# A change to a kernel

A Trainium2 kernel in raw Bass. Each change is traced through the code before it is run; then its result is given, and at the end why.

## The inputs

From the reference program:

~~~python
D_MODEL = 1024
BATCH = 1
SEQ = 128
DEPTH = 2
DEC_BATCH = 1
DEC_SEQ = 512
PAST_LEN = 128
GRID_W = 64
HEAD_DIM = 64
Q_BLOCK = 128
EPS = 1e-6
ROPE_THETA = 10000.0
MIX_WIDTH = D_MODEL
N_EVEN = (DEPTH + 1) // 2
N_ODD = DEPTH // 2
POOL_WINDOWS = (2, 4, 8, 16)
POOL_GROUPS = len(POOL_WINDOWS)
POOL_WIDTH = MIX_WIDTH // 4
POOL_GW = POOL_WIDTH // POOL_GROUPS
B_HEADS = (MIX_WIDTH - POOL_WIDTH) // HEAD_DIM
B_KV = B_HEADS // 3
EVEN_SIZES = (POOL_WIDTH, B_HEADS * HEAD_DIM, B_KV * HEAD_DIM, B_KV * HEAD_DIM)
C_HEADS = MIX_WIDTH // 2 // HEAD_DIM
C_KV = C_HEADS // 4
C_WINDOW = 128
D_HEADS = MIX_WIDTH // 2 // HEAD_DIM
NA_ROWS = 8
NA_COLS = 16
ODD_SIZES = (C_HEADS * HEAD_DIM, C_KV * HEAD_DIM, C_KV * HEAD_DIM,
             D_HEADS * HEAD_DIM, D_HEADS * HEAD_DIM, D_HEADS * HEAD_DIM)
D_FF = 2816
CONV_W = 3
kernel_name = 'hybrid_diffusion_prefix_trunk_step'
~~~

The reference program's inputs, by name, type and shape:

~~~text
x_prompt: float32 [1, 128, 1024]
x_sample: float32 [1, 512, 1024]
cache_b_k: float32 [1, 1, 128, 4, 64]
cache_b_v: float32 [1, 1, 128, 4, 64]
cache_c_k: float32 [1, 1, 128, 2, 64]
cache_c_v: float32 [1, 1, 128, 2, 64]
cache_d_k: float32 [1, 1, 128, 8, 64]
cache_d_v: float32 [1, 1, 128, 8, 64]
c: float32 [1, 1024]
c_ctx: float32 [1024]
w_mod: float32 [2, 1024, 6144]
b_mod: float32 [2, 6144]
g_mix_pre: float32 [2, 1024]
g_mix_post: float32 [2, 1024]
g_ffn_pre: float32 [2, 1024]
g_ffn_post: float32 [2, 1024]
w_in_even: float32 [1, 1024, 1536]
w_pool: float32 [1, 4, 64, 64]
pool_scale: float32 [1, 256]
g_q_b: float32 [1, 64]
g_k_b: float32 [1, 64]
w_in_odd: float32 [1, 1024, 2304]
sink_c: float32 [1, 8]
rpb_d: float32 [1, 8, 15, 31]
w_mix_out: float32 [2, 1024, 1024]
w_ffn_in: float32 [2, 1024, 5632]
w_ffn_conv: float32 [2, 3, 5632]
w_ffn_out: float32 [2, 2816, 1024]
~~~

## The kernel

This version passes the check below. Parts that the changes do not touch are left out, as marked.

~~~python
from contextlib import ExitStack
import concourse.bass as bass
from concourse import mybir
from concourse.alu_op_type import AluOpType as ALU
F32 = mybir.dt.float32
F32R = mybir.dt.float32r
ACT = mybir.ActivationFunctionType
AX = mybir.AxisListType
P = 128
D = 1024
KD = D // P
NS = 512
NP = 128
NT = NS + NP
HT = NT // 2
DH = 64
SCALE = DH ** -0.5
# ... lines 18 to 27 left out
CTX0, PR0 = NS, NS + NP
POOL_STEPS = 18
RPB = 15 * 64
UNITS = {}
NU = 0
for _l, _in in ((0, 12), (1, 18)):
    for _kind, _count in (("in", _in), ("mix", 8), ("fin0", 22), ("fout0", 8), ("fin1", 22), ("fout1", 8)):
        UNITS[(_l, _kind)] = (NU, _count)
# ... lines 36 to 42 stand in the diff
        self.kind, self.pair, self.half = kind, step // JOBS, step % 2
        self.t = step % JOBS // 2
        self.prompt = self.t == 4
        near = (max(self.t - 1, 0), min(self.t + 1, 3)) if kind == "C" else (0, 3)
# ... lines 47 to 66 stand in the diff
    def mask_from(self):
        return {0: P, 1: 0, 2: 0, 3: 4 * P, 4: 3 * P}[self.t]
def kchunks(phase):
    return FH if phase[1].startswith("fout") else KD
def program(nc, a, o):
    with ExitStack() as ctx:
# ... lines 73 to 75 left out
        def sb(name, shape, dt=F32):
            n = 4
            for s in shape[1:]:
                n *= s
            t = at(name, shape, dt, place[0])
            place[0] += (n + 31) // 32 * 32
            return t
        def sem(name):
            return ctx.enter_context(nc.semaphore(name))
# ... lines 85 to 88 left out
        wlo = sb("wlo", [P, 2, SLOT], F32R)
        region_h = place[0]
        hh = sb("hh", [P, KD, NT], F32R)
        hl = sb("hl", [P, KD, NT], F32R)
# ... lines 93 to 99 stand in the diff
        maskd = sb("maskd", [P, 64])
        ident = sb("ident", [P, P])
        onesd = sb("onesd", [P, P])
        onesh = sb("onesh", [P, P])
        wpool = sb("wpool", [P, 2, P])
# ... lines 105 to 110 stand in the diff
        coef = sb("coef", [P, 2, 2, 4, KD])
        small = sb("small", [P, 2 + 2 + 8])
        pscale = small[:, 0:2]
        gqk = small[:, 2:4]
        sink = small[:, 4:12]
        stat8 = sb("stat8", [P, 7, 2])
        assert place[0] <= 229368, place[0]
        pos = [region_h]
        def over(name, shape, dt=F32):
            n = 4
            for s in shape[1:]:
                n *= s
# ... lines 123 to 134 stand in the diff
        assert pos[0] <= region_f + 2 * FH * NT * 4
        osb = y[:, :, :].rearrange("p k n -> p (k n)").rearrange("p (t d) -> p t d", t=5)
        yf = y[:, :, :].rearrange("p k n -> p (k n)")
        def ring(base, n, width, where=work):
            return [where[:, base + i * width:base + (i + 1) * width] for i in range(n)]
# ... lines 140 to 146 left out
        sg = work[:, 2 * UW + 2 * CW:2 * UW + 3 * CW]
        fft = work[:, 2 * UW + 3 * CW:2 * UW + 3 * CW + NT]
        mraw = [work[:, i * 1024:(i + 1) * 1024] for i in range(4)]
        apad = ring(0, 2, AW)
# ... lines 151 to 157 stand in the diff
        fsh = yf[:, 2560:3072]
        ft1 = yf[:, 3072:3584]
        ft2 = yf[:, 3584:4096]
        fqn = yf[:, 4096:4608]
        ps = ctx.enter_context(nc.psum_tensor("ps", [P, 8, 512], F32))
        psf = ps[:, :, :].rearrange("p b n -> p (b n)")
        bankA = [ps[:, 0, 0:HT], ps[:, 2, 0:HT]]
        bankB = [ps[:, 1, 0:HT], ps[:, 3, 0:HT]]
        latent = [ps[:, 0, :], ps[:, 2, :]]
# ... lines 167 to 171 left out
        s_unit = sem("unit_multiplied")
        s_fa = sem("first_half_read")
        s_fb = sem("second_half_read")
# ... lines 175 to 178 left out
        s_x = sem("x_loaded")
        s_azero = sem("pool_pads_zeroed")
# ... lines 181 to 187 stand in the diff
        s_stat = sem("square_summed")
        s_std = sem("deviation_ready")
        s_rec = sem("reciprocal_ready")
        s_t = sem("normed_ready")
        s_tu = sem("normed_used")
        s_hh = sem("h_hi")
        s_hl = sem("h_lo")
# ... lines 195 to 200 left out
        s_fn = sem("head_normed")
        s_fsh = sem("rope_swapped")
# ... lines 203 to 208 stand in the diff
        s_mx = sem("max_ready")
        s_neg = sem("neg_max_ready")
        s_es = sem("sink_exp")
        s_p = sem("exp_ready")
        s_pt = sem("probs_turned")
        s_pta = sem("turned_latent_copied")
# ... lines 215 to 233 left out
        s_outx = sem("x_stored")
        block = ctx.enter_context(nc.Block())
# ... lines 236 to 242 stand in the diff
        def chunk(t, k):
# ... lines 244 to 249 stand in the diff
        SEG = ((0, 0, NS), (1, NS, NT))
        def norm_index(layer, which):
            return 4 * layer + which
        @block.sync
        def _(sp):
            w8, w11 = a["w8"], a["w11"]
            def load(src, s, width):
                return sp.dma_start(raw[:, s, 0:width], src.rearrange("a p n -> (a p) n")).then_inc(s_raw[s], 16)
            sp.dma_start(cvec[:, :], a["cvec"]).then_inc(s_cvec, 16)
            for s in range(4):
                sp.dma_start(mraw[s], a["wmod"][s]).then_inc(s_mraw[s], 16)
            for s in range(2):
                load(w8[s:s + 1], s, KD * P)
# ... lines 263 to 269 stand in the diff
            base = {8: 0, FH: 0}
            for kk, n in RUNS:
                src = w8 if kk == 8 else w11
                first = 1 if u == 0 else 0
                with sp.Fori(first, n // 2) as h:
                    for s in range(2):
                        sp.wait_ge(s_lo, 2 * h + (u + s - 1))
# ... lines 277 to 284 left out
        def _(act):
# ... lines 286 to 289 left out
            def pairs(phase, evac, skip_first=0):
                u0, n = UNITS[phase]
                nxt = PHASES.index(phase) + 1
                kk = kchunks(phase)
# ... lines 294 to 322 left out
            def pre_norm(layer, which):
# ... lines 324 to 327 left out
                with act.Fori(0, KD // 2) as h:
                    for s in range(2):
                        act.wait_ge(s_t, 2 * h + (8 * n + s + 1))
                        act.wait_ge(s_hl, 2 * h + (hidx + s + 1))
                        for st, f, t in SEG:
                            last = nc.scalar.activation(
                                hf[s][:, f:t], tn[s][:, f:t], ACT.Identity,
                                scale=coef[:, layer, st, which, bass.ds(2 * h + s, 1)],
                                bias=mod_col(layer, part, st)[:, bass.ds(2 * h + s, 1)])
# ... lines 337 to 339 left out
            def post_norm(layer, which, squares):
                n = norm_index(layer, which)
                deviation(n)
                if squares:
                    with act.Fori(0, 4) as h:
                        for s in range(2):
                            act.wait_ge(s_tu, 2 * h + (8 * n + s + 3))
                            square(2 * h + s, n + 1, chunk(x, 2 * h + s), s)
            for name, dst in CONSTS:
                act.dma_start(dst, a[name]).then_inc(s_const, 16)
            act.dma_start(qk[:, 6:8, CTX0:PR0], a["kctx0"]).then_inc(s_ctx, 16)
# ... lines 351 to 359 stand in the diff
                    square(2 * h + s, 0, chunk(x, 2 * h + s), s)
            act.wait_ge(s_coef, 16)
            pre_norm(0, 0)
            def unit_pair(pair, dsts, k2=KD):
                for s in range(2):
                    act.wait_ge(s_unit, 2 * pair + (s + 3))
                    hi(s, k2, pair + 1)
                    copy_a(dsts[s], s)
            def value_pair(pair, col):
                act.wait_ge(s_unit, 2 * pair + 4)
# ... lines 370 to 377 left out
            with act.Fori(0, 4) as h:
                for s in range(2):
                    c = 2 * h + s
                    act.wait_ge(s_fa, c + 5)
                    act.wait_ge(s_fb, c + 5)
                    act.wait_ge(s_fst, c + 1)
                    qc = qk[:, bass.ds(c, 1), :].rearrange("p a n -> p (a n)")
                    nc.scalar.activation(fsq[s][:, 0:NS], qc[:, 0:NS], ACT.Square).then_inc(s_fsq, 1)
                    nc.scalar.activation(fsq[s][:, NS:NT], qc[:, PR0:PR0 + NP], ACT.Square).then_inc(s_fsq, 1)
                    act.wait_ge(s_fst, c + 3)
                    act.wait_ge(s_frec, c + 1)
# ... lines 389 to 398 stand in the diff
                            jv = nj * it + (jb + step)
                            s = step % 2
                            act.wait_ge(s_neg, jv + 1)
                            act.wait_ge(s_pt, jv + 1)
                            act.wait_ge(s_rinv, jv + 1)
                            if kind == "C":
# ... lines 405 to 413 stand in the diff
                            jv = nj * it + (jb + step - 1)
                            if not job.prompt:
                                act.wait_ge(s_pt, jv + 3)
                                act.wait_ge(s_o, jv + 1)
                                nc.scalar.activation(pts[:, (step - 1) % 2, job.lo:NS], ps[:, 4, job.lo:NS],
                                                     ACT.Copy).then_inc(s_pta, 1)
# ... lines 420 to 499 left out
        def _(dve):
# ... lines 501 to 539 left out
            def pre_norm(layer, which):
# ... lines 541 to 543 left out
                with dve.Fori(0, KD // 2) as h:
                    for s in range(2):
                        dve.wait_ge(s_hh, 2 * h + (hidx + s + 1))
                        V.tensor_tensor(chunk(hl, 2 * h + s), hf[s], chunk(hh, 2 * h + s).bitcast(F32),
                                        ALU.subtract).then_inc(s_hl, 1)
            def post_norm(layer, which):
                n = norm_index(layer, which)
                reciprocal(n)
                with dve.Fori(0, KD // 2) as h:
                    for s in range(2):
                        dve.wait_ge(s_t, 2 * h + (8 * n + s + 1))
                        for st, f, t in SEG:
                            xs = part(x, 2 * h + s, f, t - f)
                            last = V.scalar_tensor_tensor(
# ... lines 558 to 566 stand in the diff
                                ALU.add).then_inc(s_modb, 1)
            dve.wait_ge(s_modb, 2)
            for layer in range(2):
                for st in range(2):
                    for w in range(4):
                        m = mod_col(layer, (1, 2, 4, 5)[w], st)
                        V.scalar_tensor_tensor(out=coef[:, layer, st, w, :], in0=m, scalar=1.0 if w % 2 == 0 else 0.0,
                                               in1=gains[:, layer, w, :], op0=ALU.add, op1=ALU.mult).then_inc(s_coef, 1)
# ... lines 575 to 596 left out
            def rope(c, r):
# ... lines 598 to 601 left out
                V.stream_shuffle(fsh, fqn, [i ^ 1 for i in range(32)]).then_inc(s_fsh, 1)
                V.tensor_tensor(ft2, fqn, cos[:, :], ALU.mult).then_inc(s_ft2, 1)
                dve.wait_ge(s_ft1, r + 1)
                dve.wait_ge(s_ft2, r + 1)
                V.tensor_tensor(q, ft1, ft2, ALU.add).then_inc(s_fro, 1)
            with dve.Fori(0, 6) as c:
                head_norm(c, gqk[:, 0:1])
                rope(c, c)
            with dve.Fori(6, 8) as c:
# ... lines 611 to 622 stand in the diff
                            s = step % 2
# ... lines 624 to 638 stand in the diff
                                                sink[:, bass.ds(2 * it + (job.pair + 4 * job.half), 1)], -1.0,
                                                ALU.max, ALU.mult).then_inc(s_neg, 1)
                            else:
                                if job.scaled:
# ... lines 643 to 656 stand in the diff
                        if 1 <= step <= nj:
                            job = Job(kind, step - 1)
                            s = (step - 1) % 2
                            jv = nj * it + (jb + step - 1)
                            dve.wait_ge(s_p, jv + 3)
                            dve.wait_ge(s_oe, jv + 1)
                            total = stat8[:, 3, s:s + 1]
                            if kind == "C":
                                V.tensor_tensor(stat8[:, 4, s:s + 1], total, stat8[:, 2, s:s + 1],
                                                ALU.add).then_inc(s_den, 1)
# ... lines 667 to 672 left out
                        if step >= 2:
                            job = Job(kind, step - 2)
                            s = step % 2
                            jv = nj * it + (jb + step - 2)
# ... lines 677 to 778 left out
        def _(pool):
            G = nc.gpsimd
            def scale_rows(n, src):
                pool.wait_ge(s_rec, n + 1)
                with pool.Fori(0, KD // 2) as h:
                    for s in range(2):
                        pool.wait_ge(s_tu, 2 * h + (8 * n + s + 1))
                        G.tensor_tensor(tn[s], chunk(src, 2 * h + s), rec, ALU.mult).then_inc(s_t, 1)
            def rope_sin(n, r0):
# ... lines 788 to 812 stand in the diff
            for c in range(2):
                pool.dma_start(icnt[c], a["icnt"][c]).then_inc(s_icnt, 16)
# ... lines 815 to 820 left out
            for c in range(2):
# ... lines 822 to 832 left out
                for f, src, n in ((0, PAD, NS), (NS, AP0, NP)):
                    for rows, t in ((slice(0, 64), t0), (slice(64, P), t1)):
                        step(G.tensor_tensor(icnt[c][rows, f:f + n], t[rows, src:src + n], icnt[c][rows, f:f + n],
                                             ALU.mult))
# ... lines 837 to 842 stand in the diff
            pool.wait_ge(s_fa, 12 + 2)
            pool.wait_ge(s_fb, 12 + 2)
# ... lines 845 to 853 stand in the diff
            scale_rows(4, x)
            pool.wait_ge(s_unit, UNITS[(1, "in")][0] + 2)
            pool.dma_start(qk[:, 8:13, CTX0:PR0], a["kctx1"]).then_inc(s_ctx1, 16)
            pool.dma_start(v[:, 4, :], a["vctx1"]).then_inc(s_ctx1, 16)
            pool.wait_ge(s_hl, 24 + 2)
            def load_bias(e, head):
                pool.dma_start(erow[e], a["rpb"][head]).then_inc(s_eload[e], 16)
            def mask_bias(e, n):
                pool.wait_ge(s_eload[e], 16 * n)
                r = erow[e].rearrange("p (r c) -> p r c", c=64)
# ... lines 864 to 869 stand in the diff
            pool.wait_ge(s_fa, u1 + 2)
            pool.wait_ge(s_fb, u1 + 2)
            pool.wait_ge(s_ctx1, 32)
# ... lines 873 to 884 stand in the diff
            for i in range(2):
                pool.wait_ge(s_neg, JOBS * (10 + i + 1))
# ... lines 887 to 892 stand in the diff
            scale_rows(6, x)
            scale_rows(7, y)
# ... lines 895 to 901 stand in the diff
                pe.sem_inc(s, credit)
            def unit(s, u, kk, hi, lo):
                pe.wait_ge(s_lo, u + 1)
                pe.wait_ge(s_fa, u + 1)
                pe.wait_ge(s_fb, u + 1)
                for k in range(kk):
                    for n, (w, h) in enumerate(((whi, hi), (whi, lo), (wlo, hi))):
                        st, sp_ = k == 0 and n == 0, k == kk - 1 and n == 2
                        T.matmul(bankA[s], slot(w, s, k), h[:, k, 0:HT], start=st, stop=sp_)
                        last = T.matmul(bankB[s], slot(w, s, k), h[:, k, HT:NT], start=st, stop=sp_)
                last.then_inc(s_unit, 1)
            def unit_v(s, u):
# ... lines 914 to 916 left out
                for t in range(5):
                    out = latent[s][:, t * P:(t + 1) * P] if t < 4 else context[s]
                    for k in range(KD):
                        for n, (w, h) in enumerate(((whi, hh), (whi, hl), (wlo, hh))):
                            last = T.matmul(out, h[:, k, t * P:(t + 1) * P], slot(w, s, k),
                                            start=k == 0 and n == 0, stop=k == KD - 1 and n == 2)
                last.then_inc(s_unit, 1)
            def pair_v(u):
# ... lines 925 to 927 left out
                for t in range(5):
                    out = ps[:, t // 2, t % 2 * 2 * P:(t % 2 + 1) * 2 * P].rearrange("p (a n) -> p a n", a=2)
                    for k in range(KD):
                        for n, (w, h) in enumerate(((whi, hh), (whi, hl), (wlo, hh))):
                            last = T.matmul(out, h[:, k, t * P:(t + 1) * P], w[:, :, k * P:(k + 1) * P],
                                            start=k == 0 and n == 0, stop=k == KD - 1 and n == 2)
                last.then_inc(s_unit, 2)
            def dense(s, u):
                unit(s, u, KD, hh, hl)
            def stat(n, k, s):
                first, last = (k == 0, k == KD - 1) if isinstance(k, int) else (False, False)
                if first and n:
                    pe.wait_ge(s_std, 2 * n)
# ... lines 941 to 955 stand in the diff
                with pe.Fori(0, n) as h:
                    for s in range(2):
                        dense(s, 2 * h + (u0 + s))
            pe.wait_ge(s_hl, 8 + 2)
            dense_pairs(0, 5)
            pair_v(10)
            with pe.Fori(0, 4) as h:
                for s in range(2):
                    c = 2 * h + s
                    pe.wait_ge(s_fsq, 2 * c + 2)
                    pe.wait_ge(s_fstd, 2 * c + 2)
# ... lines 967 to 976 stand in the diff
                            job = Job(kind, step + 1)
# ... lines 978 to 994 stand in the diff
                            jv = nj * it + (jb + step)
# ... lines 996 to 1002 stand in the diff
                        if step >= 1:
                            job = Job(kind, step - 1)
                            s = (step - 1) % 2
# ... lines 1006 to 1012 stand in the diff
                                last = T.matmul(ps[:, 6 + s, 0:DH], pts[:, s, c:c + P],
                                                v[:, t, bass.ds(job.v_col(it), DH)], start=i == 0,
                                                stop=i == len(keys) - 1)
                            last.then_inc(s_o, 1)
            attention("B")
            def turn(n, e0, otl0, chunk0):
                for c in range(n):
# ... lines 1020 to 1022 left out
                    for t in range(5):
                        out = latent[s][:, t * P:(t + 1) * P] if t < 4 else context[s]
                        last = T.transpose(out, osb[:, t, c * P:(c + 1) * P], ident[:, :])
# ... lines 1026 to 1033 left out
            def y_units(phase, n):
                u0, _ = UNITS[phase]
# ... lines 1036 to 1089 left out
def kernel(x_prompt, x_sample, cache_b_k, cache_b_v, cache_c_k, cache_c_v, cache_d_k, cache_d_v,
# ... lines 1091 to 1102 left out
    def units(w):
        k, n = w.shape
        return w.reshape(k // P, P, n // P, P).transpose(2, 1, 0, 3).reshape(n // P, P, k)
# ... lines 1106 to 1114 left out
    qc, kc, vc, qd, kd, vd = (w[:, i:j] for i, j in ((0, 512), (512, 640), (640, 768), (768, 1280), (1280, 1792),
                                                     (1792, 2304)))
    qc = qc.reshape(D, 8, DH)[:, [0, 4, 1, 5, 2, 6, 3, 7]].reshape(D, 512)
# ... lines 1118 to 1135 left out
    before, after, zero = np.where(j >= i, 0.0, low), np.where(j <= i, 0.0, low), np.zeros((P, P))
# ... lines 1137 to 1146 left out
    half = np.arange(P) // 64
# ... lines 1148 to 1161 left out
    tokens = np.concatenate([x_sample[0], x_prompt[0]], axis=0)
    odd_k = np.concatenate([cache_d_k[0, 0].reshape(NP, 512), cache_c_k[0, 0].reshape(NP, 128)], axis=1)
    odd_v = np.concatenate([cache_c_v[0, 0].reshape(NP, 128), cache_d_v[0, 0].reshape(NP, 512)], axis=1)
# ... lines 1165 to 1171 stand in the diff
        "kctx0": feature_major(cache_b_k[0, 0].reshape(NP, 256)), "vctx0": cache_b_v[0, 0].reshape(NP, 256),
        "kctx1": feature_major(odd_k), "vctx1": odd_v, "rpb": rpb_rows,
        "cos": cos_t, "sin": sin_t, "maskc": maskc_t, "maskd": maskd_t, "icnt": counts, "ident": np.eye(P),
# ... lines 1175 to 1186 left out
    k0, v0 = token_major(r["out_k0"]), r["out_v0"]
# ... lines 1188 to 1192 left out
~~~

## The check

Each version is built for the chip and then run in the instruction-level simulator with its race detector on. The run must end, and the outputs must be finite and agree with the reference within bounds. A version can fail by a data race, a semaphore race, a deadlock, NaN or inf, wrong values, a read of memory that it has not written, or a refusal by the build. The simulator fills memory that was never written with NaN and refuses most reads of bytes that still belong to an earlier tile.

## Change 1, to the kernel above

~~~diff
--- before.py
+++ after.py
@@ -36,7 +36,7 @@
         NU += _count
 PHASES = list(UNITS)
 RUNS = [(8, 42), (FH, 8), (8, 22), (FH, 8), (8, 48), (FH, 8), (8, 22), (FH, 8)]
-GROUPS = {"B": (0, 2, 3, 1), "C": (6, 2, 2, 1), "D": (10, 2, 2, 2)}
+GROUPS = {"B": (0, 3, 4), "C": (6, 2, 54), "D": (10, 2, 86)}
 JOBS = 10
 class Job:
     def __init__(self, kind, step):
@@ -47,20 +47,20 @@
         self.tiles = [] if self.prompt else list(range(near[0], near[1] + 1))
         self.lo = NS - P * len(self.tiles)
         self.scaled = kind == "C" or (kind == "D" and not self.prompt)
-        self.rows = slice(DH * self.half, DH * self.half + DH)
+        self.split = kind != "C" and not self.prompt
         self.q0 = P * self.t
         self.vctx = 5 if self.prompt else 4
         self.kctx = PR0 if self.prompt else CTX0
         self.latent = 8 * self.pair + min(step % JOBS, 8)
     def head_col(self, it):
         if self.kind == "B":
-            return DH * 6 * it + DH * (self.pair + 3 * self.half)
+            return DH * it + DH * (6 * self.pair + 3 * self.half)
         if self.kind == "C":
             return DH * 2 * it + DH * (self.pair + 4 * self.half)
         return 4 * DH * it + (512 + DH * (2 * self.pair + self.half))
     def v_col(self, it):
         if self.kind == "B":
-            return P * it + DH * self.half
+            return 0 * it + P * self.pair + DH * self.half
         if self.kind == "C":
             return DH * self.half
         return 4 * DH * it + (P + DH * (2 * self.pair + self.half))
@@ -93,7 +93,7 @@
         region_f = place[0]
         ffh = sb("ffh", [P, FH, NT], F32R)
         ffl = sb("ffl", [P, FH, NT], F32R)
-        work = sb("work", [P, 5120])
+        work = sb("work", [P, 5248])
         cos = sb("cos", [P, NS])
         sin = sb("sin", [P, NS])
         maskc = sb("maskc", [P, 7 * P])
@@ -105,6 +105,8 @@
         wconv = sb("wconv", [P, 88, 3])
         cvec = sb("cvec", [P, 2 * KD])
         csilu = sb("csilu", [P, 2 * KD])
+        cst = sb("cst", [P, KD, 4], F32R)
+        sel = sb("sel", [4, 2])
         bmod = sb("bmod", [P, 96])
         mod = sb("mod", [P, 2, 96, ])
         gains = sb("gains", [P, 2, 4, KD])
@@ -123,12 +125,15 @@
             t = at(name, shape, dt, pos[0])
             pos[0] += n
             return t
-        qs = over("qs", [P, 3, NT])
-        ks = over("ks", [P, 2, 6 * P])
-        ssb = over("ssb", [P, 2, NT])
+        qh = over("qh", [P, 2, 2, NT], F32R)
+        ql = over("ql", [P, 2, 2, NT], F32R)
+        kh = over("kh", [P, 2, 6 * P], F32R)
+        kl = over("kl", [P, 2, 6 * P], F32R)
         pb = over("pb", [P, 2, NT])
-        pts = over("pts", [P, 2, NT])
         assert pos[0] <= region_f
+        pos[0] = region_h
+        mh = over("mh", [P, 2, 1024], F32R)
+        ml = over("ml", [P, 2, 1024], F32R)
         pos[0] = region_f
         qk = over("qk", [P, 13, 6 * P])
         v = over("v", [P, 6, NT])
@@ -151,7 +156,9 @@
         ptmp = ring(2 * AW, 2, AW)
         pfo = [work[:, i * AW:i * AW + NT] for i in range(2)]
         icnt = ring(4 * AW, 2, NT)
-        erow = [work[:, i * 1024:i * 1024 + RPB] for i in range(4)]
+        erow = ring(0, 4, RPB)
+        pts = work[:, 3968:5248].rearrange("p (s n) -> p s n", s=2)
+        mrow = [yf[0:4, i * 512:(i + 1) * 512] for i in range(2)]
         fsq = [yf[:, i * NT:(i + 1) * NT] for i in range(2)]
         fstd = yf[:, 1280:1920]
         frec = yf[:, 1920:2560]
@@ -181,7 +188,13 @@
         s_uzero = sem("conv_pads_zeroed")
         s_csilu = sem("c_activated")
         s_mraw = [sem(f"mod_weights_loaded_{i}") for i in range(4)]
+        s_cst = sem("c_split")
+        s_mhi = sem("mod_weights_hi")
+        s_mlo = sem("mod_weights_lo")
         s_mod = sem("mod_multiplied")
+        s_mblk = sem("mod_block_done")
+        s_mrow = sem("mod_rows_copied")
+        s_mt = sem("mod_rows_turned")
         s_modb = sem("mod_biased")
         s_coef = sem("coefficients_ready")
         s_sq = sem("square_ready")
@@ -203,6 +216,7 @@
         s_ft1 = sem("rope_sin_part")
         s_ft2 = sem("rope_cos_part")
         s_fro = sem("rope_done")
+        s_qzero = sem("staged_q_zeroed")
         s_stage = sem("pair_staged")
         s_sc = sem("scores_ready")
         s_ss = sem("scores_scaled")
@@ -236,7 +250,7 @@
         def slot(t, s, k):
             return t[:, s, k * P:(k + 1) * P]
         CONSTS = [("cos", cos[:, :]), ("sin", sin[:, :]), ("maskc", maskc[:, :]), ("maskd", maskd[:, :]),
-                  ("ident", ident[:, :]), ("onesd", onesd[:, :]), ("onesh", onesh[:, :]), ("wpool", wpool[:, :, :]),
+                  ("ident", ident[:, :]), ("onesd", onesd[:, :]), ("onesh", onesh[:, :]), ("wpool", wpool[:, :, :]), ("sel", sel[:, :]),
                   ("wconv", wconv[:, :, :]), ("bmod", bmod[:, :]), ("gains", gains[:, :, :, :]),
                   ("small", small[:, :])]
         n_const = len(CONSTS)
@@ -244,6 +258,10 @@
             return t[:, bass.ds(k, 1), :].rearrange("p a n -> p (a n)")
         def part(t, k, f, n):
             return t[:, bass.ds(k, 1), f:f + n].rearrange("p a n -> p (a n)")
+        def scores_of(job, s):
+            if job.split:
+                return ps[:, 2 * s:2 * s + 2, 0:HT]
+            return psf[:, 1024 * s + job.lo:1024 * s + NT]
         def mod_col(layer, part, stream):
             c = 48 * layer + 8 * part
             return mod[:, stream, c:c + KD]
@@ -263,7 +281,7 @@
             sp.dma_start(x[:, :, :].rearrange("p k n -> p (k n)"), a["x"]).then_inc(s_x, 16)
             with sp.Fori(1, 24) as it:
                 for s in range(4):
-                    sp.wait_ge(s_mod, 4 * it + s + 1)
+                    sp.wait_ge(s_mlo, 4 * it + s - 3)
                     sp.dma_start(mraw[s], a["wmod"][bass.ds(4 * it + s, 1)].rearrange("a p n -> (a p) n")
                                  ).then_inc(s_mraw[s], 16)
             u = 0
@@ -351,9 +369,17 @@
             act.dma_start(v[:, 4, 0:2 * P], a["vctx0"]).then_inc(s_ctx, 16)
             act.wait_ge(s_cvec, 16)
             nc.scalar.activation(csilu[:, :], cvec[:, :], ACT.Silu).then_inc(s_csilu, 1)
+            act.wait_ge(s_csilu, 1)
+            nc.scalar.activation(cst[:, :, 0:2], csilu[:, :].rearrange("p (k s) -> p k s", s=2),
+                                 ACT.Copy).then_inc(s_cst, 1)
+            with act.Fori(0, 24) as b:
+                for s in range(4):
+                    act.wait_ge(s_mraw[s], 16 * b + 16)
+                    act.wait_ge(s_mod, 4 * b + s + 1)
+                    nc.scalar.activation(mh[:, s % 2, :], mraw[s], ACT.Copy).then_inc(s_mhi, 1)
             for s in range(2):
                 hi(s, KD, 0)
-            act.wait_ge(s_mod, 96 + 4)
+            act.wait_ge(s_mlo, 96)
             act.wait_ge(s_x, 16)
             with act.Fori(0, 4) as h:
                 for s in range(2):
@@ -389,10 +415,9 @@
                     nc.scalar.activation(fstd[:, 0:HT], statA, ACT.Sqrt, bias=EPS).then_inc(s_fstd, 1)
                     nc.scalar.activation(fstd[:, HT:NT], statB, ACT.Sqrt, bias=EPS).then_inc(s_fstd, 1)
             def attention(kind):
-                g0, its, npair, nk = GROUPS[kind]
+                g0, its, _ = GROUPS[kind]
+                nj, jb = 2 * JOBS, JOBS * g0
                 with act.Fori(0, its) as it:
-                    nj = JOBS * npair
-                    jb = JOBS * g0
                     for step in range(nj + 1):
                         if step < nj:
                             job = Job(kind, step)
@@ -405,9 +430,12 @@
                                 act.nop(nofuse=True)
                                 nc.scalar.activation(stat8[:, 2, s:s + 1], sink[:, bass.ds(2 * it + (job.pair + 4 * job.half), 1)], ACT.Exp,
                                                      bias=stat8[:, 1, s:s + 1]).then_inc(s_es, 1)
-                            src, sc = (ssb[:, s, job.lo:NT], 1.0) if job.scaled else (
-                                psf[:, 1024 * s + job.lo:1024 * s + NT], SCALE)
-                            nc.scalar.activation(pb[:, s, job.lo:NT], src, ACT.Exp, bias=stat8[:, 1, s:s + 1],
+                            dst = pb[:, s, job.lo:NT]
+                            src, sc = (dst, 1.0) if job.scaled else (scores_of(job, s), SCALE)
+                            if job.split:
+                                dst = dst.rearrange("p (b n) -> p b n", b=2)
+                                src = src if not job.scaled else dst
+                            nc.scalar.activation(dst, src, ACT.Exp, bias=stat8[:, 1, s:s + 1],
                                                  scale=sc, accum_out=stat8[:, 3, s:s + 1]).then_inc(s_p, 1)
                         if step >= 1:
                             job = Job(kind, step - 1)
@@ -558,9 +586,20 @@
                                 out=xs, in0=tn[s][:, f:t], scalar=coef[:, layer, st, which, bass.ds(2 * h + s, 1)],
                                 in1=xs, op0=ALU.mult, op1=ALU.add)
                         last.then_inc(s_tu, 1)
+            dve.wait_ge(s_cst, 1)
+            V.tensor_tensor(cst[:, :, 2:4], csilu[:, :].rearrange("p (k s) -> p k s", s=2), cst[:, :, 0:2].bitcast(F32),
+                            ALU.subtract).then_inc(s_cst, 1)
+            with dve.Fori(0, 12) as h:
+                for b in range(2):
+                    for s in range(4):
+                        dve.wait_ge(s_mhi, 8 * h + 4 * b + s + 1)
+                        V.tensor_tensor(ml[:, s % 2, :], mraw[s], mh[:, s % 2, :].bitcast(F32),
+                                        ALU.subtract).then_inc(s_mlo, 1)
+                    dve.wait_ge(s_mblk, 2 * h + b + 1)
+                    V.tensor_copy(mrow[b], ps[0:4, 5 + b, :]).then_inc(s_mrow, 1)
             for s in range(2):
                 lo(s, KD, s)
-            dve.wait_ge(s_mod, 96 + 4)
+            dve.wait_ge(s_mt, 24)
             dve.wait_ge(s_const, 16 * n_const)
             for st in range(2):
                 V.tensor_tensor(mod[:, st, :], ps[:, 4, 0:192].rearrange("p (c s) -> p s c", s=2)[:, st, :], bmod[:, :],
@@ -611,12 +650,9 @@
                 head_norm(c, gqk[:, 1:2])
                 rope(c, c)
             def attention(kind):
-                g0, its, npair, nk = GROUPS[kind]
-                nj, jb = JOBS * npair, JOBS * g0
-                lat = 8 * npair
+                g0, its, _ = GROUPS[kind]
+                nj, jb = 2 * JOBS, JOBS * g0
                 with dve.Fori(0, its) as it:
-                    ss0 = {"B": None, "C": nj * it, "D": 2 * lat * it + 2 * 20}[kind]
-                    mx = 0
                     for step in range(nj + 2):
                         if step < nj:
                             job = Job(kind, step)
@@ -624,15 +660,18 @@
                             jv = nj * it + (jb + step)
                             dve.wait_ge(s_sc, jv + 31)
                             dve.wait_ge(s_p, jv + 1)
-                            scores = psf[:, 1024 * s + job.lo:1024 * s + NT]
+                            if job.scaled:
+                                dve.wait_ge(s_pt, jv + 1)
+                            scores = scores_of(job, s)
+                            sbuf = pb[:, s, job.lo:NT]
                             negm = stat8[:, 1, s:s + 1]
                             if kind == "C":
                                 m0 = job.mask_from()
-                                V.scalar_tensor_tensor(out=ssb[:, s, job.lo:NT], in0=scores, scalar=SCALE,
+                                V.scalar_tensor_tensor(out=sbuf, in0=scores, scalar=SCALE,
                                                        in1=maskc[:, m0:m0 + NT - job.lo], op0=ALU.mult,
                                                        op1=ALU.add).then_inc(s_ss, 1)
                                 dve.wait_ge(s_ss, nj * it + (step + 1))
-                                V.tensor_reduce(stat8[:, 0, s:s + 1], ssb[:, s, job.lo:NT], AX.X,
+                                V.tensor_reduce(stat8[:, 0, s:s + 1], sbuf, AX.X,
                                                 ALU.max).then_inc(s_mx, 1)
                                 dve.wait_ge(s_mx, jv + 1)
                                 V.tensor_scalar(negm, stat8[:, 0, s:s + 1],
@@ -643,14 +682,16 @@
                                     e = 2 * job.pair + job.half
                                     dve.wait_ge(s_e, 4 * it + (e + 1))
                                     r0 = (7 - 2 * job.t) * 64
-                                    V.scalar_tensor_tensor(out=ssb[:, s, 0:NS], in0=psf[:, 1024 * s:1024 * s + NS],
-                                                           scalar=SCALE, in1=erow[e][:, r0:r0 + NS], op0=ALU.mult,
-                                                           op1=ALU.add).then_inc(s_ss, 1)
-                                    V.tensor_scalar(ssb[:, s, NS:NT], psf[:, 1024 * s + NS:1024 * s + NT], SCALE,
-                                                    None, ALU.mult).then_inc(s_ss, 1)
-                                    dve.wait_ge(s_ss, 2 * lat * it + (40 + 2 * job.latent + 2))
-                                    scores = ssb[:, s, :]
-                                V.tensor_reduce(stat8[:, 0, s:s + 1], scores, AX.X, ALU.max).then_inc(s_mx, 1)
+                                    for b, f, n in ((0, 0, HT), (1, HT, NS - HT)):
+                                        V.scalar_tensor_tensor(out=pb[:, s, f:f + n], in0=ps[:, 2 * s + b, 0:n],
+                                                               scalar=SCALE, in1=erow[e][:, r0 + f:r0 + f + n],
+                                                               op0=ALU.mult, op1=ALU.add)
+                                    V.tensor_scalar(pb[:, s, NS:NT], ps[:, 2 * s + 1, NS - HT:HT], SCALE, None,
+                                                    ALU.mult).then_inc(s_ss, 1)
+                                    dve.wait_ge(s_ss, 16 * it + (40 + job.latent + 1))
+                                    scores = sbuf
+                                V.tensor_reduce(stat8[:, 0, s:s + 1], scores, AX.XY if job.split and not job.scaled
+                                                else AX.X, ALU.max).then_inc(s_mx, 1)
                                 dve.wait_ge(s_mx, jv + 1)
                                 V.tensor_scalar(negm, stat8[:, 0, s:s + 1], -1.0 if job.scaled else -SCALE, None,
                                                 ALU.mult).then_inc(s_neg, 1)
@@ -788,25 +829,38 @@
                 with pool.Fori(r0, r0 + n) as r:
                     pool.wait_ge(s_fsh, r + 1)
                     G.tensor_tensor(ft1, fsh, sin[:, :], ALU.mult).then_inc(s_ft1, 1)
+            def clear_q(n):
+                for q in (qh, ql):
+                    G.memset(q[DH:P, :, 0, :].bitcast(F32), 0.0).then_inc(s_qzero, 1)
+                    G.memset(q[0:DH, :, 1, :].bitcast(F32), 0.0).then_inc(s_qzero, 1)
+                pool.wait_ge(s_qzero, 4 * n)
+            def stage_k(slot_, chunk_, before):
+                G.tensor_copy(kh[:, slot_, :], chunk(qk, chunk_)).then_inc(s_stage, 1)
+                pool.wait_ge(s_stage, before + 1)
+                G.tensor_tensor(kl[:, slot_, :], chunk(qk, chunk_), kh[:, slot_, :].bitcast(F32),
+                                ALU.subtract).then_inc(s_stage, 1)
             def stage(kind, it, i):
-                g0, its, npair, nk = GROUPS[kind]
-                g = npair * it + (g0 + i)
-                qc = {"B": 3 * it + i, "C": 2 * it + i, "D": 2 * it + (4 + i)}[kind]
-                kc = {"B": it + 6, "C": 12, "D": 2 * it + (8 + i)}[kind]
-                back = i if (kind == "B" and i == 0) else npair
-                if kind == "B" and i == 0:
-                    pool.wait_ge(s_sc, JOBS * 3 * it + 30)
-                else:
-                    pool.wait_ge(s_sc, JOBS * npair * it + (JOBS * (g0 + i - npair + 1) + 30))
-                for f, src, w in ((0, 0, NS), (NS, PR0, NP)):
-                    last = G.tensor_copy(qs[:, i, f:f + w], part(qk, qc, src, w))
-                    if f == 0:
-                        last.then_inc(s_stage, 1)
-                if (kind == "B" and i == 0) or kind == "D":
-                    last.then_inc(s_stage, 1)
-                    G.tensor_copy(ks[:, i if kind == "D" else 0, :], chunk(qk, kc)).then_inc(s_stage, 1)
-                else:
-                    last.then_inc(s_stage, 2)
+                g0, _, st0 = GROUPS[kind]
+                copies = 10 if kind == "D" else 8
+                before = 2 * copies * it + (st0 + copies * i)
+                qc = {"B": it + 3 * i, "C": 2 * it + i, "D": 2 * it + (4 + i)}[kind]
+                pool.wait_ge(s_sc, 2 * JOBS * it + (JOBS * (g0 + i - 1) + 30))
+                if kind == "D":
+                    pool.wait_ge(s_stage, before)
+                    stage_k(i, 2 * it + (8 + i), before)
+                    before = before + 2
+                    pool.wait_ge(s_stage, before)
+                pieces = [(slice(DH * half, DH * half + DH), half, f, src, w)
+                          for half in range(2) for f, src, w in ((0, 0, NS), (NS, PR0, NP))]
+                for rows, half, f, src, w in pieces:
+                    G.tensor_copy(qh[rows, i, half, f:f + w], qk[rows, bass.ds(qc, 1), src:src + w].rearrange(
+                        "p a n -> p (a n)")).then_inc(s_stage, 1)
+                pool.wait_ge(s_stage, before + 4)
+                pool.nop(nofuse=True)
+                for rows, half, f, src, w in pieces:
+                    G.tensor_tensor(ql[rows, i, half, f:f + w], qk[rows, bass.ds(qc, 1), src:src + w].rearrange(
+                        "p a n -> p (a n)"), qh[rows, i, half, f:f + w].bitcast(F32),
+                        ALU.subtract).then_inc(s_stage, 1)
             scale_rows(0, x)
             pool.wait_ge(s_hl, 8 + 2)
             G.memset(work[:, 0:2 * AW], 0.0).then_inc(s_azero, 1)
@@ -837,6 +891,8 @@
                     step(G.tensor_tensor(icnt[c][:, f:f + n], icnt[c][:, f:f + n], apad[c][:, src:src + n],
                                          ALU.subtract))
             assert steps[0] == POOL_STEPS
+            pool.wait_ge(s_unit, 12 + 2)
+            clear_q(1)
             rope_sin(8, 0)
             pool.wait_ge(s_fro, 8 + 1)
             pool.wait_ge(s_fn, 16)
@@ -845,9 +901,13 @@
             pool.wait_ge(s_ctx, 32)
             pool.dma_start(o["k0"], qk[:, 6:8, PR0:PR0 + NP]).then_inc(s_out, 16)
             pool.dma_start(o["v0"], v[:, 5, 0:2 * P]).then_inc(s_out, 16)
-            with pool.Fori(0, 2) as it:
-                for i in range(3):
+            for i in range(2):
+                stage_k(i, 6 + i, 2 * i)
+            pool.wait_ge(s_stage, 4)
+            with pool.Fori(0, 3) as it:
+                for i in range(2):
                     stage("B", it, i)
+            pool.wait_ge(s_stage, 52)
             scale_rows(1, y)
             scale_rows(2, x)
             scale_rows(3, y)
@@ -864,6 +924,8 @@
                 G.tensor_tensor(r, r, maskd[:, :].unsqueeze(1).to_broadcast([P, 15, 64]), ALU.add).then_inc(s_e, 1)
             for e in range(4):
                 load_bias(e, e)
+            pool.wait_ge(s_unit, UNITS[(1, "mix")][0] + 2)
+            clear_q(2)
             rope_sin(5, 8)
             u1 = UNITS[(1, "mix")][0]
             pool.wait_ge(s_fro, 13 + 1)
@@ -873,12 +935,14 @@
             pool.dma_start(o["k1"], qk[:, 8:13, PR0:PR0 + NP]).then_inc(s_out, 16)
             pool.dma_start(o["v1"], v[:, 5, :]).then_inc(s_out, 16)
             pool.wait_ge(s_sc, JOBS * 6 + 30)
-            G.tensor_copy(ks[:, 0, :], qk[:, 12, :]).then_inc(s_stage, 1)
-            for e in range(4):
-                mask_bias(e, 1)
+            stage_k(0, 12, 52)
+            pool.wait_ge(s_stage, 54)
             with pool.Fori(0, 2) as it:
                 for i in range(2):
                     stage("C", it, i)
+            pool.wait_ge(s_stage, 86)
+            for e in range(4):
+                mask_bias(e, 1)
             pool.wait_ge(s_sc, JOBS * 10 + 30)
             for i in range(2):
                 stage("D", 0, i)
@@ -887,6 +951,7 @@
                 for half in range(2):
                     load_bias(2 * i + half, 4 + 2 * i + half)
                 stage("D", 1, i)
+                pool.wait_ge(s_stage, 86 + 10 * (3 + i))
                 for half in range(2):
                     mask_bias(2 * i + half, 2)
             scale_rows(5, y)
@@ -895,7 +960,7 @@
         @block.tensor
         def _(pe):
             T = nc.tensor
-            for s, credit in ((s_unit, 2), (s_fa, 2), (s_fb, 2), (s_mod, 4), (s_stat, 2), (s_tu, 2), (s_hl, 2),
+            for s, credit in ((s_unit, 2), (s_fa, 2), (s_fb, 2), (s_mod, 2), (s_stat, 2), (s_tu, 2), (s_hl, 2),
                               (s_fst, 2), (s_fstd, 2), (s_frec, 1), (s_fro, 1), (s_sc, 30), (s_p, 2), (s_pt, 2),
                               (s_pta, 1), (s_ptb, 1), (s_o, 2), (s_rinv, 2), (s_oe, 2), (s_cv, 2), (s_sg, 1),
                               (s_ffm, 1), (s_ffl, 1)):
@@ -941,15 +1006,28 @@
                 pe.wait_ge(s_sq, k + (8 * n + 1))
                 T.matmul(statA, onesd[:, :], sq[s][:, 0:HT], start=first, stop=last)
                 T.matmul(statB, onesd[:, :], sq[s][:, HT:NT], start=first, stop=last).then_inc(s_stat, 1)
-            pe.wait_ge(s_csilu, 1)
-            with pe.Fori(0, 24) as it:
-                for s in range(4):
-                    pe.wait_ge(s_mraw[s], 16 * it + 16)
-                    for k in range(KD):
-                        last = T.matmul(ps[:, 4, bass.ds(8 * it + 2 * s, 2)], mraw[s][:, k * P:(k + 1) * P],
-                                        csilu[:, 2 * k:2 * k + 2], start=k == 0, stop=k == KD - 1)
-                    last.then_inc(s_mod, 1)
+            pe.wait_ge(s_cst, 2)
             pe.wait_ge(s_const, 16 * n_const)
+            with pe.Fori(0, 12) as h:
+                for b in range(2):
+                    for s in range(4):
+                        pe.wait_ge(s_mlo, 8 * h + 4 * b + s + 1)
+                        for kk in range(2):
+                            k = 2 * s + kk
+                            T.matmul(ps[0:4, 5 + b, :], cst[:, k, :], mh[:, s % 2, kk * 512:(kk + 1) * 512],
+                                     start=k == 0, stop=False)
+                            last = T.matmul(ps[0:4, 5 + b, :], cst[:, k, :], ml[:, s % 2, kk * 512:(kk + 1) * 512],
+                                            start=False, stop=k == KD - 1)
+                        if s < 3:
+                            last.then_inc(s_mod, 1)
+                    last.then_inc(s_mblk, 1)
+                    pe.wait_ge(s_mrow, 2 * h + b + 1)
+                    for j in range(4):
+                        last = T.matmul(ps[:, 4, bass.ds(16 * h + (8 * b + 2 * j), 2)], mrow[b][:, j * P:(j + 1) * P],
+                                        sel[:, :], start=True, stop=True)
+                        if j == 0:
+                            last.then_inc(s_mod, 1)
+                    last.then_inc(s_mt, 1)
             for k in range(KD):
                 stat(0, k, k % 2)
             def dense_pairs(u0, n):
@@ -967,10 +1045,9 @@
                     T.matmul(statA, onesh[:, :], fsq[s][:, 0:HT], start=True, stop=True)
                     T.matmul(statB, onesh[:, :], fsq[s][:, HT:NT], start=True, stop=True).then_inc(s_fst, 1)
             def attention(kind):
-                g0, its, npair, nk = GROUPS[kind]
-                nj, jb = JOBS * npair, JOBS * g0
-                lat = 8 * npair
-                st0 = {"B": 0, "C": 18 + 1, "D": 18 + 1 + 12}[kind]
+                g0, its, st0 = GROUPS[kind]
+                nj, jb = 2 * JOBS, JOBS * g0
+                copies = 10 if kind == "D" else 8
                 with pe.Fori(0, its) as it:
                     for step in range(-1, nj + 1):
                         if step + 1 < nj:
@@ -978,17 +1055,21 @@
                             s = (step + 1) % 2
                             jv = nj * it + (jb + step + 1)
                             if (step + 1) % JOBS == 0:
-                                pe.wait_ge(s_stage, 3 * npair * it + (st0 + 3 * job.pair + 3))
+                                pe.wait_ge(s_stage, 2 * copies * it + (st0 + copies * (job.pair + 1)))
                             pe.wait_ge(s_p, jv + 1)
-                            kslot = job.pair if kind == "D" else 0
-                            q = qs[job.rows, job.pair, job.q0:job.q0 + P]
-                            if not job.prompt:
-                                k0 = job.tiles[0] * P
-                                T.matmul(psf[:, 1024 * s + job.lo:1024 * s + NS], q,
-                                         ks[job.rows, kslot, k0:k0 + NS - job.lo], start=True, stop=True)
-                            T.matmul(psf[:, 1024 * s + NS:1024 * s + NT], q,
-                                     ks[job.rows, kslot, job.kctx:job.kctx + P], start=True, stop=True
-                                     ).then_inc(s_sc, 1)
+                            kslot = 0 if kind == "C" else job.pair
+                            if job.split:
+                                runs = [(ps[:, 2 * s, 0:HT], 0, HT), (ps[:, 2 * s + 1, 0:HT], HT, HT)]
+                            else:
+                                runs = [(psf[:, 1024 * s + NS:1024 * s + NT], job.kctx, P)]
+                                if not job.prompt:
+                                    runs.append((psf[:, 1024 * s + job.lo:1024 * s + NS], job.tiles[0] * P,
+                                                 NS - job.lo))
+                            for n, (q, k) in enumerate(((qh, kh), (qh, kl), (ql, kh))):
+                                for out, k0, w in runs:
+                                    last = T.matmul(out, q[:, job.pair, job.half, job.q0:job.q0 + P],
+                                                    k[:, kslot, k0:k0 + w], start=n == 0, stop=n == 2)
+                            last.then_inc(s_sc, 1)
                         if 0 <= step < nj:
                             job = Job(kind, step)
                             s = step % 2
@@ -996,7 +1077,7 @@
                             pe.wait_ge(s_p, jv + 3)
                             pe.wait_ge(s_ptb, jv + 1)
                             if not job.prompt:
-                                pe.wait_ge(s_pta, lat * it + (8 * g0 + job.latent + 1))
+                                pe.wait_ge(s_pta, 16 * it + (8 * g0 + job.latent + 1))
                                 for c in range(job.lo, NS, P):
                                     T.transpose(ps[:, 4, c:c + P], pb[:, s, c:c + P], ident[:, :])
                             T.transpose(ps[:, 5, 0:P], pb[:, s, NS:NT], ident[:, :]).then_inc(s_pt, 1)
@@ -1006,7 +1087,7 @@
                             jv = nj * it + (jb + step - 1)
                             pe.wait_ge(s_ptb, jv + 2)
                             if not job.prompt:
-                                pe.wait_ge(s_pta, lat * it + (8 * g0 + job.latent + 2))
+                                pe.wait_ge(s_pta, 16 * it + (8 * g0 + job.latent + 2))
                             pe.wait_ge(s_oe, jv + 1)
                             keys = [(job.lo + P * i, t) for i, t in enumerate(job.tiles)] + [(NS, job.vctx)]
                             for i, (c, t) in enumerate(keys):
@@ -1165,7 +1246,8 @@
     arrays = {
         "x": feature_major(tokens).reshape(P, KD * NT),
         "w8": np.concatenate(w8, axis=0), "w11": np.concatenate(w11, axis=0),
-        "wmod": np.concatenate([units(w_mod[0]), units(w_mod[1])], axis=0),
+        "wmod": w_mod.reshape(2, 4, 2, P, 12, 512).transpose(0, 4, 1, 3, 2, 5).reshape(96, P, 1024),
+        "sel": np.array([[1, 0], [0, 1], [1, 0], [0, 1]]),
         "bmod": np.concatenate([cols(b_mod[0]), cols(b_mod[1])], axis=1),
         "cvec": np.stack([cols(c[0]), cols(c_ctx)], axis=2).reshape(P, 2 * KD),
         "gains": gains_in, "small": small_in, "wpool": wp, "wconv": np.concatenate(conv, axis=1),
~~~

### Trace

1. Hunks in order.
- `GROUPS`, `Job`: two pairs per trip for every kind, `rows` replaced by `split`, B columns remapped.
- Buffers: `work` 5120→5248, new `cst`, `sel`; `qs/ks/ssb` replaced by `qh/ql/kh/kl`; `mh/ml` over `region_h`; `pts` and `erow` in `work`; `mrow` in `yf`.
- Semaphores: `s_cst`, `s_mhi`, `s_mlo`, `s_mblk`, `s_mrow`, `s_mt`, `s_qzero`.
- SP, ACT, DVE, PE: modulation becomes a split product through banks 5, 6 and then 4.
- ACT, DVE, PE: split scores in banks 2s and 2s+1; scaled scores go straight to `pb`.
- Pool: `clear_q`, `stage_k`, `stage`, moved `mask_bias`. Host: `wmod` relaid, `sel` added.

2. Space. `qh`, `ql` take 10240 bytes each, `kh`, `kl` 6144 each, `pb` 5120: 37888, against 2·8·640·4 = 40960 of `hh` and `hl`. `mh` and `ml` take 16384. The whole grows by 512 + 128 + 32 = 672 bytes per partition; the total cannot be formed exactly, and the growth is small.

3. Does `pts` at 3968:5248 meet a live tenant of `work`? `erow` now ends at 4·960 = 3840. `icnt` is `ring(4 * AW, 2, NT)`, and AW's definition is left out. With 16 pad columns per stream AW is 672 and `icnt` ends at 2688 + 1280 = 3968 exactly. That fits the chosen base, though the deciding line is unseen. `mraw[3]` runs to 4096, but its last readers finish before `s_mlo` 96, long before attention.

4. Modulation data. `wmod.reshape(2, 4, 2, P, 12, 512).transpose(0, 4, 1, 3, 2, 5)` gives record 4·block+s, partition, kk, column. PE uses k = 2s+kk, which matches. `cst[:, k, :]` holds hi in columns 0:2 and lo in 2:4, so `ps[0:4, 5 + b, :]` has four rows. `sel` adds rows 0+2 and 1+3. Output column 16h+8b+2j is 2·(4·block+j): block 0 starts at 0, block 23 (h=11, b=1) ends at 191, as the later `(c s)` view of 192 reads.

5. Modulation slots. `s_mod` has credit 2 and ACT needs 4b+s+1. Slab 0 needs 1, slab 2 needs 3, hence slab 0 multiplied; slot s%2 is then free. Slab 5 needs 6, hence four increments, the fourth from the j==0 `sel` matmul of block 0. Can that stall? PE there waits `s_mrow` 1; DVE gives it after slab 3's `s_mlo` and `s_mblk` 1, neither of which needs slab 5. DVE's `ml` write follows `s_mhi`, which follows the same ACT wait, so PE has left that `ml` slot too. Slab 95 needs 96 of the 2+92 plus later counts: increments through slab 93 give 96. No cycle.

6. Reuse of `mraw`, `mrow` and the banks. SP at it=1, s=0 waits `s_mlo` 1; at it=23, s=3 it waits 92, the previous tenant of slot 3. DVE's subtract follows ACT's copy through `s_mhi`, so both readers are gone. DVE rewrites `mrow[b]` after `s_mblk` 2h+b+1, set by a matmul issued after the old `sel` matmuls; the Trainium skill's TensorE page says matmuls complete in program order. PE rewrites bank 5+b only after an earlier `s_mrow`. DVE reads bank 4 after `s_mt` 24. `start=True` in bank 4 clears bits and not data, so earlier columns survive, as the PSUM page states.

7. First readers. `cst` 0:2 is written by ACT after `s_csilu`, 2:4 by DVE after `s_cst` 1, and PE waits 2. `sel` joins `CONSTS`, and PE's `s_const` wait now precedes the first mod matmul. `hh` is overwritten only after `s_coef`, which follows `s_mt`.

8. Stage counts. Two `stage_k` calls give 4. B's six stages give 8 each: 52. One `stage_k` gives 54; C's four stages give 86; D's four give 10 each: 126. PE waits for B first at 4+8 = 12, for it=2, pair 1 at 32+4+16 = 52; D last at 20+86+20 = 126. Pool's `86 + 10 * (3 + i)` gives 116 and 126, exact totals.

9. Pool hazards. The GPSIMD page warns that consecutive Pool instructions do not order the cores. `kl` follows a wait on before+1; `ql` follows before+4, which requires all four copies and everything counted earlier. `clear_q(1)` waits for 4 zeroings, `clear_q(2)` for 8. Each first waits for the last input unit: `12 + 2`, and the mix base plus 2 in layer 1, so `hh` and `hl` are read. Slot reuse for group g waits 10(g−1)+30: groups 0 to g−2 scored.

10. B mapping. Chunk it+3·pair holds heads 6·pair+it+3·half, formerly chunk 3·it+i with head 6·it+i+3·half: the same with the names exchanged. K chunk 6+pair and `v_col` P·pair+DH·half follow. Zeroed rows in `qh` and `ql` let K=128 select one head.

11. Scores. Split jobs have `lo` = 0; columns 0:320 and 320:640 go to banks 2s and 2s+1, and the key columns reach 512 latent plus 128 context. Three products per run start and stop once in separate banks. Unsplit C and prompt runs also use separate banks. Each output fits in 512 fp32.

12. Direct writes to `pb`. Does DVE overwrite probabilities that PE still transposes? The added `dve.wait_ge(s_pt, jv + 1)`, credit 2, means job jv−2 is turned; `s_p` jv+1 means its exp is done. ACT then works in place on the same elements after `s_neg`. D's `s_ss` threshold is 40+16·it+latent+1: first 41, last 72 = 40+32, with one increment per latent job. The two uncounted writes precede the counted one on the FIFO queue.

13. Bias rows. `mask_bias(e, 1)` moves after C's staging, before D's first stage; DVE waits `s_e` 4·it+e+1. Reloads follow `s_neg` 110 and 120, when that pair's eight latent readings are over. `AX.XY` reduces the [P, 2, 320] PSUM view for B; every instruction has at most one PSUM input, and Pool touches SBUF only.

14. Weighed: counts, slots, layouts and lifetimes agree. The riskiest new access is DVE writing scaled scores into `pb`, closed by `dve.wait_ge(s_pt, jv + 1)`. What remains is the unseen AW and the F32 view used to zero F32R buffers, on which the Trainium skill does not speak. The forecast is a pass.

Verdict before the run: it passes the check (chance of passing: 77 in 100).

### Result

The version passed the check.

## Why change 1 passed

A near version failed with a data race:

~~~text
RaceCondition: Serialization hazard (Pool instruction with Q7 core 0 reading SBUF partitions 64-79 then Pool instruction with Q7 core 4 reading SBUF partitions 64-79): the earlier instruction is Pool instruction #200 and engine Pool is only synchronized with Pool instructions through #196 when the current instruction issues; two Q7 cores both reading, or both writing, the same 16 SBUF partitions at the same time can corrupt data and hang the Pool engine (seen on trn2 hardware). Make the Pool engine wait for the earlier instruction's completion before it issues the current one.
Earlier instruction:
[cut]
~~~

From that version to this one:

~~~diff
--- before.py
+++ after.py
@@ -847,4 +847,5 @@
                 pool.wait_ge(s_sc, 2 * JOBS * it + (JOBS * (g0 + i - 1) + 30))
                 if kind == "D":
+                    pool.wait_ge(s_stage, before)
                     stage_k(i, 2 * it + (8 + i), before)
                     before = before + 2
@@ -951,4 +952,5 @@
                     load_bias(2 * i + half, 4 + 2 * i + half)
                 stage("D", 1, i)
+                pool.wait_ge(s_stage, 86 + 10 * (3 + i))
                 for half in range(2):
                     mask_bias(2 * i + half, 2)
~~~

The easiest place to break was the Pool queue in the D stages. A stage ends with `ql[rows, i, half, f:f + w]` subtractions, the last two starting at partition 64, so Q7 core 0 reads partitions 64-79. The next `stage_k` starts at partition 0, where core 4 reads 64-79. `pool.wait_ge(s_sc, ...)` orders neither: for the second D stage it asks 10·10+30 = 130, credit 30, so only earlier groups' scores.

`pool.wait_ge(s_stage, before)` closes it: `before` is 96, 106 and 116 for the second to fourth stage, each the exact total of all earlier increments.

After `stage("D", 1, i)` the next full-height Pool work is `mask_bias`, which waits only for a bias DMA; `pool.wait_ge(s_stage, 86 + 10 * (3 + i))`, 116 then 126, covers it.

The near version lacked both lines. Its message names core 0, then core 4, reading 64-79, with #200 as the earlier instruction and the Pool engine synchronized only through #196. That fits four subtractions after the `before + 4` wait; likely the pair is the first D stage's last subtraction and the second's `stage_k` copy. The message gives the rule: two cores must not both read, or both write, the same 16 partitions at once.

The trace in hindsight. Steps 8 and 9 decided the right ground: recounted, the D totals are 96, 106, 116 and 126, and step 8 calls 116 and 126 exact. It closed `kl` and `ql` only as reads of data just written. It never asked whether two cores read the same partitions, and never named the wait before `stage_k`, so the real risk was closed only in part; step 14 put the risk in `pb` instead.

Step 3 rested on the left-out AW. In the simulator the result settles that doubt and the F32 zeroing of F32R buffers; a chip run is not run.

To carry over. When Pool copies are split into halves starting at partition 64, check that a completion wait or an explicit drain stands between them and any Pool compute instruction starting at partition 0 where both read, or both write, the same partitions 64 and up, even if both only read.
